# A change to a kernel

A Trainium2 kernel in Tile. Each change is traced through the code before it is run; then its result is given, and at the end why.

## The inputs

From the reference program:

~~~python
D_MODEL = 1024
BATCH = 1
SEQ = 512
DEPTH = 1
HEAD_DIM = 64
ROPE_DIM = HEAD_DIM // 4
ROPE_THETA = 500000.0
NORM_EPS = 1e-6
ATTN_SCALE = HEAD_DIM ** -0.5
NSA_HEADS = 8
NSA_GROUPS = 2
NSA_REP = NSA_HEADS // NSA_GROUPS
CMP_LEN = 32
CMP_STRIDE = 16
CMP_HIDDEN = 256
SEL_BLOCK = 64
SEL_TOPN = 8
WINDOW = 512
WIN_QBLOCK = 128
NSA_QCHUNK = 64
MOBA_HEADS = 8
MOBA_BLOCK = 256
MOBA_TOPK = 3
MOBA_QCHUNK = 16
PAD_MULT = 256
D_FF = ((-(-8 * D_MODEL // 3)) + 255) // 256 * 256
PLE_DIM = 256
IN_SPLITS = ((NSA_HEADS * HEAD_DIM,) + (NSA_GROUPS * HEAD_DIM,) * 6 + (3 * NSA_HEADS,)
             + (MOBA_HEADS * HEAD_DIM,) * 3 + (D_MODEL, D_MODEL))
IN_COLS = sum(IN_SPLITS)
IN_CUTS = tuple(int(c) for c in np.cumsum(IN_SPLITS)[:-1])
kernel_name = 'hybrid_nsa_moba_swiglu_ple'
_drawn_inputs = setup_inputs
def setup_inputs(seed: int = 0) -> dict:
    key = jax.random.key(seed)
    ks = jax.random.split(key, 25)
    def normal(k, shape, scale):
        return jax.random.normal(k, shape, jnp.float32) * scale
    def gain(k, n):
        return 1.0 + 0.1 * jax.random.normal(k, (DEPTH, n), jnp.float32)
    L, dh = DEPTH, HEAD_DIM
    nsa_w, moba_w = NSA_HEADS * dh, MOBA_HEADS * dh
    return {
        'x': normal(ks[0], (BATCH, SEQ, D_MODEL), 1.0),
        'p': normal(ks[1], (DEPTH, BATCH, SEQ, PLE_DIM), 1.0),
        'positions': jnp.tile(jnp.arange(SEQ, dtype=jnp.int32)[None, :], (BATCH, 1)),
        'g_mix': gain(ks[2], D_MODEL),
        'w_in': normal(ks[3], (L, D_MODEL, IN_COLS), D_MODEL ** -0.5),
        'nsa_q_gain': gain(ks[4], dh),
        'nsa_kc_gain': gain(ks[5], dh),
        'nsa_ks_gain': gain(ks[6], dh),
        'nsa_kw_gain': gain(ks[7], dh),
        'nsa_pe_k': normal(ks[8], (L, CMP_LEN, dh), 0.1),
        'nsa_pe_v': normal(ks[9], (L, CMP_LEN, dh), 0.1),
        'nsa_ck_w1': normal(ks[10], (L, CMP_LEN * dh, CMP_HIDDEN), (CMP_LEN * dh) ** -0.5),
        'nsa_ck_w2': normal(ks[11], (L, CMP_HIDDEN, dh), CMP_HIDDEN ** -0.5),
        'nsa_cv_w1': normal(ks[12], (L, CMP_LEN * dh, CMP_HIDDEN), (CMP_LEN * dh) ** -0.5),
        'nsa_cv_w2': normal(ks[13], (L, CMP_HIDDEN, dh), CMP_HIDDEN ** -0.5),
        'moba_q_gain': gain(ks[14], dh),
        'moba_k_gain': gain(ks[15], dh),
        'w_up_nsa': normal(ks[16], (L, nsa_w, D_MODEL), nsa_w ** -0.5),
        'w_up_moba': normal(ks[17], (L, moba_w, D_MODEL), moba_w ** -0.5),
        'w_out': normal(ks[18], (L, D_MODEL, D_MODEL), D_MODEL ** -0.5),
        'g_ffn': gain(ks[19], D_MODEL),
        'w_ffn_in': normal(ks[20], (L, D_MODEL, 2 * D_FF), D_MODEL ** -0.5),
        'w_ffn_out': normal(ks[21], (L, D_FF, D_MODEL), D_FF ** -0.5),
        'g_ple': gain(ks[22], D_MODEL),
        'w_ple_gate': normal(ks[23], (L, D_MODEL, D_MODEL), D_MODEL ** -0.5),
        'w_ple_proj': normal(ks[24], (L, PLE_DIM, D_MODEL), PLE_DIM ** -0.5),
    }
def setup_inputs(seed=0):
    import zlib
    import numpy as np
    out = dict(_drawn_inputs(seed))
    spreads = {}
    factors = {'nsa_q_gain': 7.878,
     'nsa_kc_gain': 8.0,
     'nsa_ks_gain': 8.0,
     'nsa_kw_gain': 8.0,
     'nsa_pe_k': 8.0,
     'nsa_pe_v': 4.021,
     'moba_q_gain': 7.311,
     'moba_k_gain': 7.804,
     'g_ple': 3.466}
    for name, (base, spread) in spreads.items():
        noise = np.random.default_rng([zlib.crc32(name.encode()), seed]).standard_normal(out[name].shape)
        drawn = base * np.exp(spread * noise) if base else spread * noise
        out[name] = __import__('jax').numpy.asarray(drawn.astype(out[name].dtype))
    for name, factor in factors.items():
        out[name] = (out[name] * factor).astype(out[name].dtype)
    return out
~~~

## The kernel

This version passes the check below.

~~~python
from contextlib import ExitStack
import numpy as np
import concourse.bass as bass
import concourse.tile as tile
from concourse import mybir
from concourse._compat import with_exitstack
from concourse.masks import make_identity
F32 = mybir.dt.float32
F32R = mybir.dt.float32r
I32 = mybir.dt.int32
AF = mybir.ActivationFunctionType
OP = mybir.AluOpType
AX = mybir.AxisListType
PSUM = bass.MemoryType.PSUM
S = 512
D = 1024
KT = D // 128
QT = S // 128
DH = 64
DFF = 2816
NF = DFF // 128
EPS = 1e-6
NCMP = 32
CH = 256
BIG = 1.0e30
INV_FREQ = [float.fromhex(v) for v in (
    "0x1.0000000000000p+0", "0x1.8d275e0000000p-3", "0x1.3411900000000p-5", "0x1.ddee9c0000000p-8",
    "0x1.72ba440000000p-10", "0x1.1f91f00000000p-12", "0x1.be21880000000p-15", "0x1.5a0f4e0000000p-17")]
TWO_PI_PARTS = (6.25, 0.033203125, -1.78813934326171875e-05, -2.0e-09)
def split_two_pi():
    from fractions import Fraction
    rest = Fraction(6283185307179586476925286766559, 10 ** 30)
    parts = []
    for _ in range(6):
        e = 0
        while rest * 2 ** e < 32:
            e += 1
        q = int(rest * 2 ** e)
        parts.append(float(Fraction(q, 2 ** e)))
        rest -= Fraction(q, 2 ** e)
    return parts
class Weights:
    def __init__(self, nc, pool, units):
        self.nc, self.pool, self.units = nc, pool, units
        self.raw, self.done = {}, {}
        self.n_raw = self.n_split = self.n_get = 0
        self.low_on_pool = False
    def load(self, upto):
        while self.n_raw < min(upto, len(self.units)):
            i = self.n_raw
            src, n = self.units[i][1], self.units[i][2]
            t = self.pool.tile([128, 1024], F32, name=f"wr{i}", tag="wr", bufs=3)
            for a, b in self.pieces(i, n):
                self.nc.sync.dma_start(t[:, a:b], src[:, a:b])
            self.raw[i] = t
            self.n_raw += 1
    def pieces(self, i, n):
        return [(0, n // 2), (n // 2, n)] if i == 0 else [(0, n)]
    def split(self, upto):
        while self.n_split < min(upto, len(self.units)):
            i = self.n_split
            self.load(i + 1)
            n = self.units[i][2]
            t = self.raw.pop(i)
            h = self.pool.tile([128, 1024], F32R, name=f"wh{i}", tag="wh", bufs=2)
            l = self.pool.tile([128, 1024], F32R, name=f"wl{i}", tag="wl", bufs=2)
            eng = self.nc.gpsimd if self.low_on_pool else self.nc.vector
            for a, b in self.pieces(i, n):
                self.nc.scalar.activation(h[:, a:b], t[:, a:b], AF.Copy)
                eng.tensor_sub(l[:, a:b], t[:, a:b], h[:, a:b].bitcast(F32))
            self.done[i] = (h, l)
            self.n_split += 1
    def ahead(self):
        self.split(self.n_get + 1)
    def get(self, key):
        i = self.n_get
        assert self.units[i][0] == key, (self.units[i][0], key)
        self.n_get += 1
        self.split(i + 2)
        self.load(i + 5)
        return self.done.pop(i)
def run(gen):
    for _ in gen:
        pass
def weave(main, side, ratio=1.0):
    acc, alive = 0.0, True
    for _ in main:
        acc += ratio
        while acc >= 1.0 and alive:
            acc -= 1.0
            try:
                next(side)
            except StopIteration:
                alive = False
        yield
    if alive:
        yield from side
def chain(*gens):
    for g in gens:
        yield from g
@with_exitstack
def hybrid_kernel(ctx: ExitStack, tc: tile.TileContext, a, out):
    nc = tc.nc
    cp = ctx.enter_context(tc.tile_pool(name="cp", bufs=1))
    big = ctx.enter_context(tc.tile_pool(name="big", bufs=18))
    wp = ctx.enter_context(tc.tile_pool(name="wp", bufs=3))
    pp = ctx.enter_context(tc.tile_pool(name="pp", bufs=2))
    sp = ctx.enter_context(tc.tile_pool(name="sp", bufs=5))
    ps = ctx.enter_context(tc.tile_pool(name="ps", bufs=1, space=PSUM))
    if MS is not None:
        ctx.enter_context(tc.manual_schedule(engines=MS))
    V, A, G, T = nc.vector, nc.scalar, nc.gpsimd, nc.tensor
    def t8(name, dt=F32R):
        return big.tile([128, 4, 512], dt, name=name, tag="t8")
    def t2(name, dt=F32):
        return sp.tile([128, 512], dt, name=name, tag="t2")
    def t5(name, dt=F32):
        return pp.tile([128, 1280], dt, name=name, tag="t5")
    def bank(name, tag="mm", dt=F32):
        return ps.tile([128, 512], dt, name=name, tag=tag, bufs=4 if tag == "mm" else 2)
    def small(name, shape, dt=F32, bufs=2):
        return sp.tile(shape, dt, name=name, tag=name.rstrip("0123456789_"), bufs=bufs)
    units = []
    for nm, n in (("qn", 1024),):
        units += [((nm, i), a[nm][i], n) for i in range(4)]
    units += [(("kvc", i), a["kvc"][i], 1024) for i in range(2)]
    units += [(("cb", i), a["cb"][i], 512) for i in range(4)]
    hw = [(("k1", i), a["k1"][i], 1024) for i in range(4)] + [(("v1", i), a["v1"][i], 1024) for i in range(4)]
    for i in range(4):
        units += [(("cc", i), a["cc"][i], 560)] + hw[2 * i:2 * i + 2]
    units += [(("ga", i), a["ga"][i], 1024) for i in range(16)]
    for nm in ("qm", "km", "vm"):
        units += [((nm, i), a[nm][i], 1024) for i in range(4)]
    for nm, c in (("un", 4), ("um", 4), ("wo", 8), ("fi", 44)):
        units += [((nm, i), a[nm][i], 1024) for i in range(c)]
    for o in range(8):
        for j in range(3):
            n = 1024 if j < 2 else 768
            units.append((("fo", o * 3 + j), a["fo"][o][:, j * 1024:j * 1024 + n], n))
    units += [(("pj", i), a["pj"][i], 1024) for i in range(2)]
    units += [(("pg", i), a["pg"][i], 1024) for i in range(8)]
    W = Weights(nc, wp, units)
    x_in = [t8(f"xin{i}", F32) for i in range(2)]
    warm = cp.tile([128, 1], F32, name="warm")
    V.memset(warm, 0.0)
    A.activation(warm, warm, AF.Sin)
    gv = cp.tile([128, 3, KT], F32, name="gv")
    nc.sync.dma_start(gv, a["gv"])
    pos_i = cp.tile([128, 5], I32, name="pos_i")
    xh = [t8(f"xh{i}") for i in range(2)]
    xl = [t8(f"xl{i}") for i in range(2)]
    def norm_split(src, gain, h, l):
        V.tensor_scalar(h, src, gain, None, op0=OP.mult)
        V.scalar_tensor_tensor(l, src, gain, h.bitcast(F32), op0=OP.mult, op1=OP.subtract)
    ssum = cp.tile([128, 512], F32, name="ssum")
    def add_square(src, first):
        if first:
            A.activation(ssum, src, AF.Square)
        else:
            q = t2("sqx")
            A.activation(q, src, AF.Square)
            G.tensor_tensor(ssum, ssum, q, op=OP.add)
    for kt in range(KT):
        src = x_in[kt // 4][:, kt % 4, :]
        nc.sync.dma_start(src, a["xT"][kt])
        if kt == 0:
            W.load(1)
        if kt == 2:
            nc.sync.dma_start(pos_i, a["pos"])
        if kt % 2 == 1:
            W.load(min(kt // 2 + 1, 3))
        norm_split(src, gv[:, 0, kt:kt + 1], xh[kt // 4][:, kt % 4, :], xl[kt // 4][:, kt % 4, :])
        if kt == 0:
            W.split(1)
        add_square(src, kt == 0)
    ident = cp.tile([128, 128], F32, name="ident")
    make_identity(nc, ident)
    identr = cp.tile([128, 128], F32R, name="identr")
    V.tensor_copy(identr, ident)
    ones = cp.tile([128, 128], F32, name="ones")
    V.memset(ones, 1.0)
    hg = cp.tile([128, 6, DH], F32, name="hg")
    nc.sync.dma_start(hg, a["hg"].rearrange("(o h) d -> o h d", o=1).broadcast_to([128, 6, DH]))
    pe = cp.tile([128, 2, 2, 16], F32, name="pe")
    nc.sync.dma_start(pe, a["pe"])
    G.tensor_scalar(hg[:, 0], hg[:, 0], -0.125, None, op0=OP.mult)
    G.tensor_scalar(hg[:, 4], hg[:, 4], -0.125, None, op0=OP.mult)
    big_mask = cp.tile([128, 512], F32, name="big_mask")
    G.memset(big_mask, 0.0)
    G.affine_select(big_mask[:, 384:512], big_mask[:, 384:512], pattern=[[-1, 128]], base=0,
                    channel_multiplier=1, compare_op=OP.is_ge, fill=BIG)
    cmp_one = cp.tile([128, QT, NCMP], F32, name="cmp_one")
    cmp_big = cp.tile([128, QT, NCMP], F32, name="cmp_big")
    G.memset(cmp_one, 1.0)
    G.memset(cmp_big, 0.0)
    for t, f in ((cmp_one, 0.0), (cmp_big, BIG)):
        G.affine_select(t, t, pattern=[[128, QT], [-16, NCMP]], base=-31, channel_multiplier=1,
                        compare_op=OP.is_ge, fill=f)
    cs2 = cp.tile([128, 5, 16], F32, name="cs2")
    sn2 = cp.tile([128, 5, 16], F32, name="sn2")
    def rope_tables():
        pf = small("rp_", [128, 5], bufs=1)
        V.tensor_copy(pf, pos_i)
        fr = small("rf_", [128, 8], bufs=1)
        for i, f in enumerate(INV_FREQ):
            V.memset(fr[:, i:i + 1], f)
        ang = small("ra_", [128, 5, 8], bufs=1)
        for i in range(5):
            V.tensor_scalar(ang[:, i, :], fr, pf[:, i:i + 1], None, op0=OP.mult)
        kk = small("rk_", [128, 5, 8], bufs=1)
        V.tensor_scalar(kk, ang, 1.0 / (2.0 * np.pi), 12582912.0, op0=OP.mult, op1=OP.add)
        V.tensor_scalar(kk, kk, -12582912.0, None, op0=OP.add)
        for part in split_two_pi():
            V.scalar_tensor_tensor(ang, kk, -part, ang, op0=OP.mult, op1=OP.add)
        pi = 3.1415925
        V.tensor_scalar(ang, ang, pi, -pi, op0=OP.min, op1=OP.max)
        ab = small("rb_", [128, 5, 8], bufs=1)
        V.scalar_tensor_tensor(ab, ang, -1.0, ang, op0=OP.mult, op1=OP.max)
        V.tensor_scalar(ab, ab, -1.0, float(np.pi / 2), op0=OP.mult, op1=OP.add)
        A.activation(sn2[:, :, 8:16], ang, AF.Sin)
        A.activation(cs2[:, :, 0:8], ab, AF.Sin)
        G.tensor_copy(cs2[:, :, 8:16], cs2[:, :, 0:8])
        G.tensor_scalar(sn2[:, :, 0:8], sn2[:, :, 8:16], -1.0, None, op0=OP.mult)
    rope_tables()
    def rms_stats(name, want_half=True):
        b = bank(name + "b", "s")
        for i in range(QT):
            T.matmul(b[:, i:i + 1], ssum[:, i * 128:(i + 1) * 128], ones[:, 0:1], start=True, stop=True)
        ms = small("ms_", [128, QT])
        V.tensor_scalar(ms, b[:, :QT], 1.0 / D, EPS, op0=OP.mult, op1=OP.add)
        rn = cp.tile([128, QT], F32, name=name + "rn")
        G.tensor_tensor(rn, ms, half_neg[:, :QT], op=OP.pow)
        rhn = cp.tile([128, QT], F32, name=name + "rh")
        V.tensor_scalar(rhn, rn, 0.5, None, op0=OP.mult)
        c = bank(name + "c", "s")
        dg = t2("dg")
        for i in range(QT):
            V.tensor_scalar(dg[:, i * 128:(i + 1) * 128], ident, rhn[:, i:i + 1], None, op0=OP.mult)
            T.matmul(c[:, i * 128:(i + 1) * 128], ones, dg[:, i * 128:(i + 1) * 128], start=True, stop=True)
        rb = cp.tile([128, 512], F32, name="rb", tag="rb", bufs=1)
        V.tensor_copy(rb, c)
        return rb, rn, rhn
    half_neg = cp.tile([128, 8], F32, name="half_neg")
    V.memset(half_neg, -0.5)
    def xk(kt):
        return xh[kt // 4][:, kt % 4, :], xl[kt // 4][:, kt % 4, :]
    def natural(nm, n, banks):
        for u in range(4):
            wh, wl = W.get((nm, u))
            for tt in range(QT):
                sl = slice(tt * 128, (tt + 1) * 128)
                for j in range(2):
                    kt = 2 * u + j
                    h, l = xk(kt)
                    mh, ml = wh[:, j * n:(j + 1) * n], wl[:, j * n:(j + 1) * n]
                    o = banks[tt][:, :n]
                    T.matmul(o, h[:, sl], mh, start=kt == 0, stop=False)
                    T.matmul(o, h[:, sl], ml, start=False, stop=False)
                    T.matmul(o, l[:, sl], mh, start=False, stop=kt == KT - 1)
                yield
    def tmm(o, wh, wl, j, h, l, start, stop):
        sl = slice(j * 128, (j + 1) * 128)
        T.matmul(o, wh[:, sl], h, start=start, stop=False)
        T.matmul(o, wh[:, sl], l, start=False, stop=False)
        T.matmul(o, wl[:, sl], h, start=False, stop=stop)
    def ttile(key, o, kts=KT):
        wh, wl = W.get(key)
        for kt in range(KT):
            h, l = xk(kt)
            tmm(o, wh, wl, kt, h, l, kt == 0, kt == KT - 1)
            yield
    def head_norm(items, nh, np_, gain):
        n = nh * DH
        p = slice(0, np_)
        v3 = lambda t: t.rearrange("p (h d) -> p h d", d=DH)
        es = []
        et = t8("et", F32) if len(items) > 1 else None
        for k, (src, ti, rn, r2, dst) in enumerate(items):
            e = (et[:, k, :] if et is not None else t2("e"))[p, :n]
            A.activation(e, src, AF.Square)
            ss = small("ss_", [128, 8], bufs=4)
            V.tensor_reduce(ss[p, :nh], v3(e), axis=AX.X, op=OP.add)
            V.tensor_scalar(ss[p, :nh], ss[p, :nh], r2, EPS, op0=OP.mult, op1=OP.add)
            f = small("hf_", [128, 8], bufs=4)
            G.tensor_tensor(f[p, :nh], ss[p, :nh], half_neg[p, :nh], op=OP.pow)
            if rn is not None:
                V.tensor_scalar(f[p, :nh], f[p, :nh], rn, None, op0=OP.mult)
            V.tensor_tensor(v3(e), v3(src), f[p, :nh].unsqueeze(2).to_broadcast([np_, nh, DH]), op=OP.mult)
            es.append(e)
        for e, (src, ti, rn, r2, dst) in zip(es, items):
            e3 = v3(e)
            V.tensor_tensor(e3, e3, gain[p].unsqueeze(1).to_broadcast([np_, nh, DH]), op=OP.mult)
            w = t2("rope")[p]
            ra = w[:, 0:nh * 16].rearrange("p (h d) -> p h d", d=16)
            rc = w[:, 128:128 + nh * 16].rearrange("p (h d) -> p h d", d=16)
            cs = cs2[p, ti].unsqueeze(1).to_broadcast([np_, nh, 16])
            s1 = sn2[p, ti, 0:8].unsqueeze(1).to_broadcast([np_, nh, 8])
            s2 = sn2[p, ti, 8:16].unsqueeze(1).to_broadcast([np_, nh, 8])
            G.tensor_tensor(ra, e3[:, :, 0:16], cs, op=OP.mult)
            G.tensor_tensor(rc[:, :, 0:8], e3[:, :, 8:16], s1, op=OP.mult)
            G.tensor_tensor(rc[:, :, 8:16], e3[:, :, 0:8], s2, op=OP.mult)
            G.tensor_tensor(e3[:, :, 0:16], ra, rc, op=OP.add)
            A.activation(dst[:, :, 0:DH], e3, AF.Copy)
            V.tensor_sub(dst[:, :, DH:128], e3, dst[:, :, 0:DH].bitcast(F32))
    def s3(t, nh, p=128):
        return t[:p, :nh * 128].rearrange("p (h d) -> p h d", d=128)
    def put_q(b, nh, dst):
        A.activation(dst, b[:, :nh * 128].bitcast(F32).rearrange("p (h t) -> p h t", h=nh), AF.Copy)
    def put_k(b, nh, dst1, dst2):
        v = b[:, :nh * 128].bitcast(F32).rearrange("p (h t) -> p h t", h=nh)
        V.tensor_copy(dst1, v)
        A.activation(dst2[0:64], v[64:128], AF.Copy)
        A.activation(dst2[64:128], v[0:64], AF.Copy)
    def transpose_heads(st, h0, nh, put, tag, *dst):
        b = bank("tb", tag, F32R)
        for i in range(nh):
            T.transpose(b[:, i * 128:(i + 1) * 128], st[:, (h0 + i) * 128:(h0 + i + 1) * 128], identr)
        put(b, nh, *dst)
    def put_v(src, rn, dst):
        v = src.rearrange("p (h d) -> p h d", d=DH)
        A.activation(dst[:, :, 0:DH], v, AF.Copy, scale=rn)
        V.scalar_tensor_tensor(dst[:, :, DH:128], v, rn, dst[:, :, 0:DH].bitcast(F32), op0=OP.mult, op1=OP.subtract)
    tts = lambda tt: slice(tt * 128, (tt + 1) * 128)
    def norm_heads(banks, gain):
        W.ahead()
        sts, items = [], []
        for tt in range(QT):
            if tt % 2 == 0:
                two = t8("hst").rearrange("p a b -> p (a b)")
            st = two[:, (tt % 2) * 1024:(tt % 2) * 1024 + 1024]
            items.append((banks[tt], tt, rn0[:, tt:tt + 1], r20[:, tt:tt + 1], s3(st, 8)))
            sts.append(st)
        head_norm(items, 8, 128, gain)
        return sts
    def q_heads(sts, dst, tag):
        for tt in range(QT):
            for i in range(2):
                transpose_heads(sts[tt], 4 * i, 4, put_q, tag, dst[i][:, :, tts(tt)])
                yield
    nb = [bank(f"qn{t}") for t in range(QT)]
    nat_q = natural("qn", 512, nb)
    for _ in range(12):
        next(nat_q)
    rb0, rn0, rhn0 = rms_stats("st0")
    r20 = cp.tile([128, QT], F32, name="r20")
    V.tensor_tensor(r20, rn0, rn0, op=OP.mult)
    V.tensor_scalar(r20, r20, 1.0 / DH, None, op0=OP.mult)
    run(nat_q)
    QN = [t8(f"QN{i}") for i in range(2)]
    side = q_heads(norm_heads(nb, hg[:, 0]), QN, "s")
    XX = {}
    def compress_in(i, nm):
        o = bank(nm + "T", "v")
        yield from ttile(("kvc", i), o)
        kt_ = t2("kct")
        V.scalar_tensor_tensor(kt_, o, 2.0, rb0, op0=OP.mult, op1=OP.mult)
        x32 = t5("x32")
        xv = x32[:, :1024].rearrange("p (j c) -> p j c", j=16)
        G.memset(xv[:, :, 31::32], 0.0)
        for g in range(2):
            gs = slice(64 * g, 64 * g + 64)
            kv = kt_[gs].rearrange("p (c j s) -> p s j c", s=2, j=8)
            for s in range(2):
                for hf in range(2):
                    eng = V if (g * 4 + s * 2 + hf) % 2 else G
                    eng.tensor_tensor(xv[64 * s:64 * s + 64, 8 * hf:8 * hf + 8, 32 * g:32 * g + 31],
                                      kv[:, s, :, hf:hf + 31],
                                      pe[gs, i, s, 8 * hf:8 * hf + 8].unsqueeze(2).to_broadcast([64, 8, 31]),
                                      op=OP.add)
        xx = t8(nm + "xx")
        xf = xx.rearrange("p a b -> p (a b)").rearrange("p (j e c) -> p j e c", j=16, e=2)
        A.activation(xf[:, :, 0, :], xv, AF.Copy)
        V.tensor_sub(xf[:, :, 1, :], xv, xf[:, :, 0, :].bitcast(F32))
        XX[nm] = xx
        yield
    yield_all = weave(chain(compress_in(0, "k"), compress_in(1, "v")), side, 0.8)
    run(yield_all)
    KN = [t8("KN1"), t8("KN2")]
    VN = t8("VN")
    gsig = cp.tile([128, QT, 24], F32, name="gsig")
    def kv_chunk(banks, i, gain):
        W.ahead()
        ks = t5("kst", F32R)
        items = []
        for tt in range(QT):
            b = banks[tt]
            items.append((b[:, 0:128], tt, rn0[:, tt:tt + 1], r20[:, tt:tt + 1],
                          s3(ks[:, tt * 256:(tt + 1) * 256], 2)))
            put_v(b[:, 128:256], rn0[:, tt:tt + 1],
                  VN[:, tt, :].rearrange("p (h d) -> p h d", d=128)[:, 2 * i:2 * i + 2, :])
            if i == 1:
                tg = small("tg_", [128, 24])
                A.activation(tg, b[:, 256:280], AF.Tanh, scale=rhn0[:, tt:tt + 1])
                V.tensor_scalar(gsig[:, tt, :], tg, 0.5, 0.5, op0=OP.mult, op1=OP.add)
        head_norm(items, 2, 128, gain)
        return ks
    def k_put(ks, i, tag):
        for tt in range(QT):
            st = ks[:, tt * 256:(tt + 1) * 256]
            transpose_heads(st, 0, 2, put_k, tag, KN[0][:, 2 * i:2 * i + 2, tts(tt)], KN[1][:, 2 * i:2 * i + 2, tts(tt)])
            yield
    nb = [bank(f"cb{t}") for t in range(QT)]
    run(natural("cb", 256, nb))
    side_b = k_put(kv_chunk(nb, 0, hg[:, 2]), 0, "mm")
    hid = {}
    def hidden(nm):
        xf = XX.pop(nm).rearrange("p a b -> p (a b)").rearrange("p (j c) -> p j c", j=16)
        o = bank(nm + "hid")
        for u in range(4):
            wh, wl = W.get((nm + "1", u))
            for j in range(4):
                T.matmul(o[:, :CH], xf[:, 4 * u + j], wh[:, j * CH:(j + 1) * CH], start=u + j == 0, stop=False)
                T.matmul(o[:, :CH], xf[:, 4 * u + j], wl[:, j * CH:(j + 1) * CH], start=False, stop=u * j == 9)
                if j % 2:
                    yield
        tmp = t2("htmp")
        A.activation(tmp[0:64, :CH], o[64:128, :CH], AF.Copy)
        z = t2("hz")
        V.tensor_tensor(z[0:64, :CH], o[0:64, :CH], tmp[0:64, :CH], op=OP.add)
        A.activation(tmp[0:64, :CH], z[0:64, :CH], AF.Tanh, scale=0.5)
        V.scalar_tensor_tensor(z[0:64, :CH], tmp[0:64, :CH], 1.0, z[0:64, :CH], op0=OP.add, op1=OP.mult)
        hid[nm] = z
    KC = cp.tile([128, 2, 64], F32R, name="KC")
    MI = t8("MI").rearrange("p a b -> p (a b)")
    VC = MI[:, 0:1024].rearrange("p (h d) -> p h d", d=128)
    w2h = MI[:, 1024:1280].rearrange("p (i m d) -> p i m d", i=2, m=2)
    w2l = MI[:, 1280:1536].rearrange("p (i m d) -> p i m d", i=2, m=2)
    w2r = t2("w2r")[:, :256].rearrange("p (i m d) -> p i m d", i=2, m=2)
    nc.sync.dma_start(w2r, a["w2"])
    A.activation(w2h, w2r, AF.Copy)
    V.tensor_sub(w2l, w2r, w2h.bitcast(F32))
    G.memset(VC.bitcast(F32), 0.0)
    def cmp_kv(i, nm):
        b = bank(nm + "t2")
        z = hid.pop(nm)
        for m in range(2):
            T.transpose(b[:, m * 64:(m + 1) * 64], z[0:64, m * 128:(m + 1) * 128], ident[0:64, 0:64])
        hs = MI[:, 1536 + 256 * i:1792 + 256 * i].rearrange("p (m e c) -> p m e c", m=2, e=2)
        bv = b[:, :128].rearrange("p (m c) -> p m c", m=2)
        A.activation(hs[:, :, 0, :], bv, AF.Copy, scale=0.5)
        V.scalar_tensor_tensor(hs[:, :, 1, :], bv, 0.5, hs[:, :, 0, :].bitcast(F32), op0=OP.mult, op1=OP.subtract)
        yield
        o = bank(nm + "o2")
        for m in range(2):
            st = hs[:, m].rearrange("p e c -> p (e c)")
            T.matmul(o[:, :DH], st, w2h[:, i, m], start=m == 0, stop=False)
            T.matmul(o[:, :DH], st, w2l[:, i, m], start=False, stop=m == 1)
        tmp = small("ct_", [64, DH])
        A.activation(tmp, o[64:128, :DH], AF.Copy)
        kc = small("kc_", [64, DH])
        V.tensor_tensor(kc, o[0:64, :DH], tmp, op=OP.add)
        yield
        if nm == "k":
            st = s3(t2("kcs", F32R), 1, 64)
            head_norm([(kc, 4, None, 1.0 / DH, st)], 1, 64, hg[:, 1])
            yield
            b = bank("kcT", "mm", F32R)
            T.transpose(b[:, 0:64], st[:, 0, :], identr[0:64, 0:64])
            v = b[:, 0:64].bitcast(F32)
            V.tensor_copy(KC[:, 0], v)
            A.activation(KC[0:64, 1], v[64:128], AF.Copy)
            A.activation(KC[64:128, 1], v[0:64], AF.Copy)
        else:
            st = t2("vcs", F32R)[0:64, 0:128]
            A.activation(st[:, 0:DH], kc, AF.Copy)
            V.tensor_sub(st[:, DH:128], kc, st[:, 0:DH].bitcast(F32))
            for h in range(8):
                g, hh = divmod(h, 4)
                A.activation(VC[32 * hh:32 * hh + 32, h, :], st[32 * g:32 * g + 32, :].bitcast(F32), AF.Copy)
        yield
    nb = [bank(f"cc{t}", "s" if t < 2 else "v") for t in range(QT)]
    nat = natural("cc", 280, nb)
    hid_g = chain(hidden("k"), hidden("v"))
    for u in range(4):
        for _ in range(4):
            next(nat)
            next(side_b, None)
            next(hid_g, None)
    run(chain(nat, hid_g))
    side_c = k_put(kv_chunk(nb, 1, hg[:, 3]), 1, "mm")
    GT = []
    def gates(i0, i1):
        for i in range(i0, i1):
            o = bank("ga")
            yield from ttile(("ga", i), o)
            z = t2("gz")
            V.tensor_tensor(z, o, rb0, op=OP.mult)
            if i % 4 == 0:
                GT.append(t8(f"GT{i}", F32))
            A.activation(GT[i // 4][:, i % 4, :], z, AF.Tanh)
    PCH = t8("PC")
    def cmp_scores():
        for qt in range(QT):
            b = bank("sc")
            for h in range(8):
                o = b[:, h * NCMP:(h + 1) * NCMP]
                g = h // 4
                q = QN[h // 4][:, h % 4, tts(qt)]
                T.matmul(o, q, KC[:, 0, g * NCMP:(g + 1) * NCMP], start=True, stop=False)
                T.matmul(o, q, KC[:, 1, g * NCMP:(g + 1) * NCMP], start=False, stop=True)
            d = t2("cd")
            dv = d[:, :256].rearrange("p (h c) -> p h c", h=8)
            V.tensor_tensor(dv, b[:, :256].rearrange("p (h c) -> p h c", h=8),
                            cmp_big[:, qt].unsqueeze(1).to_broadcast([128, 8, NCMP]), op=OP.add)
            m = small("cm_", [128, 8])
            V.tensor_reduce(m, dv, axis=AX.X, op=OP.min)
            V.tensor_tensor(dv, dv, m.unsqueeze(2).to_broadcast([128, 8, NCMP]), op=OP.subtract)
            A.activation(d[:, :256], d[:, :256], AF.Exp, scale=-1.0)
            G.tensor_tensor(dv, dv, cmp_one[:, qt].unsqueeze(1).to_broadcast([128, 8, NCMP]), op=OP.mult)
            s = small("cu_", [128, 8])
            V.tensor_reduce(s, dv, axis=AX.X, op=OP.add)
            V.tensor_scalar(s, s, 1e-30, None, op0=OP.max)
            V.reciprocal(s, s)
            V.tensor_tensor(s, s, gsig[:, qt, 0:24:3], op=OP.mult)
            V.tensor_tensor(dv, dv, s.unsqueeze(2).to_broadcast([128, 8, NCMP]), op=OP.mult)
            yield
            pt = bank("pc")
            for g in range(2):
                T.transpose(pt[:, g * 128:(g + 1) * 128], d[:, g * 128:(g + 1) * 128], ident)
            pv_ = pt[:, 0:256].rearrange("p (g t) -> p g t", g=2)
            A.activation(PCH[:, 0:2, tts(qt)], pv_, AF.Copy)
            V.tensor_sub(PCH[:, 2:4, tts(qt)], pv_, PCH[:, 0:2, tts(qt)].bitcast(F32))
            yield
    YN = {}
    def finish_head(pv, h, dst, ybuf):
        tmp = t2("yt")
        A.activation(tmp[0:64], pv[64:128], AF.Copy)
        if h % 2 == 0:
            ybuf[0] = t2("yf")
        y = ybuf[0]
        V.tensor_tensor(y[64 * (h % 2):64 * (h % 2) + 64], pv[0:64], tmp[0:64], op=OP.add)
        if h % 2:
            A.activation(dst[0][:, h // 2, :], y, AF.Copy)
            V.tensor_sub(dst[1][:, h // 2, :], y, dst[0][:, h // 2, :].bitcast(F32))
    P_OFF = [0, 128, 384, 768]
    def attention(jobs, Q, dst):
        prev = None
        ybuf = [None]
        pv = [None]
        def score(job, st, qt):
            n = 128 * (qt + 1)
            b = bank("sb", "s")
            q = Q[job["h"] // 4][:, job["h"] % 4, tts(qt)]
            T.matmul(b[:, :n], q, job["k1"][:, :n], start=True, stop=False)
            T.matmul(b[:, :n], q, job["k2"][:, :n], start=False, stop=True)
            p = st["p"][:, P_OFF[qt]:P_OFF[qt] + n]
            V.tensor_tensor_reduce(out=p, in0=b[:, :n], in1=big_mask[:, 512 - n:512], op0=OP.add, op1=OP.min,
                                   scale=1.0, scalar=3.0e38, accum_out=st["m"][:, qt:qt + 1])
            A.activation(p, p, AF.Exp, bias=st["m"][:, qt:qt + 1], scale=-1.0, accum_out=st["s"][:, qt:qt + 1])
        def normalize(job, st):
            s = st["s"]
            V.tensor_scalar(s, s, 1e-30, None, op0=OP.max)
            V.reciprocal(s, s)
            if job["gate"] is not None:
                V.tensor_tensor(s, s, job["gate"], op=OP.mult)
            for qt in range(QT):
                n = 128 * (qt + 1)
                p = st["p"][:, P_OFF[qt]:P_OFF[qt] + n]
                V.tensor_scalar(p, p, s[:, qt:qt + 1], None, op0=OP.mult)
        def turn(job, st, kb):
            b = bank("pt")
            for qt in range(kb, QT):
                T.transpose(b[:, tts(qt)], st["p"][:, P_OFF[qt] + kb * 128:P_OFF[qt] + kb * 128 + 128], ident)
            ph, pl = t2("ph", F32R), t2("pl", F32R)
            v = b[:, kb * 128:]
            A.activation(ph[:, kb * 128:], v, AF.Copy)
            V.tensor_sub(pl[:, kb * 128:], v, ph[:, kb * 128:].bitcast(F32))
            st["ph", kb], st["pl", kb] = ph, pl
        def apply(job, st, kb):
            if job["first"] and kb == 0:
                pv[0] = bank("pv", "v")
            o = pv[0][:, kb * 128:]
            T.matmul(o, job["v"](kb), st.pop(("ph", kb))[:, kb * 128:], start=job["first"] and kb == 0, stop=False)
            T.matmul(o, job["v"](kb), st.pop(("pl", kb))[:, kb * 128:], start=False,
                     stop=job["last"] and kb == QT - 1)
            if job["last"] and kb == QT - 2 and job["cmp"] is not None:
                vc, ph, pl = job["cmp"]
                T.matmul(pv[0], vc, ph, start=False, stop=False)
                T.matmul(pv[0], vc, pl, start=False, stop=False)
        for i in range(len(jobs) + 1):
            cur = None
            if i < len(jobs):
                cur = (jobs[i], {"p": t5("p"), "m": small("am_", [128, QT]), "s": small("as_", [128, QT])})
                score(*cur, 3)
                yield
                score(*cur, 2)
                yield
            if prev:
                turn(*prev, 0)
                yield
            if cur:
                score(*cur, 1)
                yield
            if prev:
                turn(*prev, 1)
                apply(*prev, 0)
                yield
            if cur:
                score(*cur, 0)
                normalize(*cur)
                yield
            if prev:
                turn(*prev, 2)
                apply(*prev, 1)
                yield
                turn(*prev, 3)
                apply(*prev, 2)
                yield
                apply(*prev, 3)
                if prev[0]["last"]:
                    finish_head(pv[0], prev[0]["h"], dst, ybuf)
                yield
            prev = cur
    jobs = []
    for h in range(8):
        g, hh = divmod(h, 4)
        for kind in range(2):
            kvh = 2 * kind + g
            jobs.append(dict(
                h=h, first=kind == 0, last=kind == 1, k1=KN[0][:, kvh, :], k2=KN[1][:, kvh, :],
                v=lambda kb, kvh=kvh: VN[:, kb, kvh * 128:(kvh + 1) * 128],
                gate=gsig[:, :, 3 * h + 1 + kind],
                cmp=(VC[:, h, :], PCH[:, g, :], PCH[:, 2 + g, :])))
    YN = [t8("YNh"), t8("YNl")]
    cmp_side = chain(side_c, weave(cmp_kv(0, "k"), cmp_kv(1, "v")), cmp_scores())
    W.low_on_pool = True
    run(weave(weave(attention(jobs, QN, YN), gates(0, 16), 0.9), cmp_side, 1.0))
    W.low_on_pool = False
    QM = [t8(f"QM{i}") for i in range(2)]
    def k_heads(sts):
        for tt in range(QT):
            for i in range(2):
                transpose_heads(sts[tt], 4 * i, 4, put_k, "s", KM[i][0][:, :, tts(tt)], KM[i][1][:, :, tts(tt)])
                yield
    nb = [bank(f"qm{t}") for t in range(QT)]
    run(natural("qm", 512, nb))
    side = q_heads(norm_heads(nb, hg[:, 4]), QM, "mm")
    nb = [bank(f"km{t}", "s" if t < 2 else "v") for t in range(QT)]
    run(weave(natural("km", 512, nb), side, 0.9))
    sts = norm_heads(nb, hg[:, 5])
    KM = [[t8(f"KM{i}{j}") for j in range(2)] for i in range(2)]
    side = k_heads(sts)
    nb = [bank(f"vm{t}") for t in range(QT)]
    run(weave(natural("vm", 512, nb), side, 0.9))
    VM = [t8(f"VM{i}") for i in range(2)]
    for tt in range(QT):
        for i in range(2):
            put_v(nb[tt][:, i * 256:(i + 1) * 256], rn0[:, tt:tt + 1],
                  VM[i][:, tt, :].rearrange("p (h d) -> p h d", d=128))
    jobs = []
    for h in range(8):
        i, hh = divmod(h, 4)
        jobs.append(dict(
            h=h, first=True, last=True, k1=KM[i][0][:, hh, :], k2=KM[i][1][:, hh, :],
            v=lambda kb, i=i, hh=hh: VM[i][:, kb, hh * 128:(hh + 1) * 128], gate=None, cmp=None))
    YM = [t8("YMh"), t8("YMl")]
    def up(nm, Y, done, kts=(0, 1, 2, 3)):
        for i in range(4):
            wh, wl = W.get((nm, i))
            for j in range(2):
                o = bank(nm + "o")
                for kt in range(4):
                    tmm(o, wh, wl, j * 4 + kt, Y[0][:, kt, :], Y[1][:, kt, :], kt == 0, kt == 3)
                    yield
                done(2 * i + j, o)
    def up_nsa_done(o, b):
        t = GT[o // 4][:, o % 4, :]
        V.scalar_tensor_tensor(t, t, 1.0, b, op0=OP.add, op1=OP.mult)
    W.low_on_pool = True
    run(weave(attention(jobs, QM, YM), up("un", YN, up_nsa_done), 0.42))
    W.low_on_pool = False
    MH = [t8(f"MH{i}") for i in range(2)]
    ML = [t8(f"ML{i}") for i in range(2)]
    def up_moba_done(o, b):
        ta = GT[o // 4][:, o % 4, :]
        tb = GT[2 + o // 4][:, o % 4, :]
        V.scalar_tensor_tensor(tb, tb, 1.0, b, op0=OP.add, op1=OP.mult)
        G.tensor_tensor(ta, ta, tb, op=OP.add)
        h, l = MH[o // 4][:, o % 4, :], ML[o // 4][:, o % 4, :]
        A.activation(h, ta, AF.Copy)
        V.tensor_sub(l, ta, h.bitcast(F32))
    run(up("um", YM, up_moba_done))
    X2 = [t8(f"X2{i}", F32) for i in range(2)]
    for i in range(2):
        nc.sync.dma_start(X2[i], a["xT"][4 * i:4 * i + 4].rearrange("k p t -> p k t"))
    xh = [t8(f"x2h{i}") for i in range(2)]
    xl = [t8(f"x2l{i}") for i in range(2)]
    def residual(o, b, scale, gi):
        t = X2[o // 4][:, o % 4, :]
        V.scalar_tensor_tensor(t, b, scale, t, op0=OP.mult, op1=OP.add)
        norm_split(t, gv[:, gi, o:o + 1], xh[o // 4][:, o % 4, :], xl[o // 4][:, o % 4, :])
        add_square(t, o == 0)
    mk = lambda kt: (MH[kt // 4][:, kt % 4, :], ML[kt // 4][:, kt % 4, :])
    w01 = [W.get(("wo", o)) for o in range(2)]
    b01 = [bank("wob") for o in range(2)]
    for kts in (range(6), range(6, 8)):
        for o in range(2):
            for kt in kts:
                tmm(b01[o], *w01[o], kt, *mk(kt), kt == 0, kt == 7)
    for o in range(2):
        residual(o, b01[o], 0.5, 1)
    for o in range(2, 8):
        wh, wl = W.get(("wo", o))
        b = bank("wob")
        for kt in range(8):
            tmm(b, wh, wl, kt, *mk(kt), kt == 0, kt == 7)
        residual(o, b, 0.5, 1)
    HH = [t8(f"HH{i}") for i in range(6)]
    HL = [t8(f"HL{i}") for i in range(6)]
    for m in range(NF):
        bg, bu = bank("fg"), bank("fu")
        if m == 0:
            w0 = W.get(("fi", 0))
            w1 = W.get(("fi", 1))
            for kt in range(7):
                tmm(bg, *w0, kt, *xk(kt), kt == 0, False)
            for kt in range(7):
                tmm(bu, *w1, kt, *xk(kt), kt == 0, False)
            tmm(bg, *w0, 7, *xk(7), False, True)
            tmm(bu, *w1, 7, *xk(7), False, True)
            rb1, _, _ = rms_stats("st1")
        else:
            for b, i in ((bg, 0), (bu, 1)):
                wh, wl = W.get(("fi", 2 * m + i))
                for kt in range(KT):
                    tmm(b, wh, wl, kt, *xk(kt), kt == 0, kt == KT - 1)
        zg, th, u = t2("zg"), t2("th"), t2("u")
        V.tensor_tensor(zg, bg, rb1, op=OP.mult)
        A.activation(th, zg, AF.Tanh)
        V.scalar_tensor_tensor(u, bu, 2.0, rb1, op0=OP.mult, op1=OP.mult)
        V.scalar_tensor_tensor(zg, th, 1.0, zg, op0=OP.add, op1=OP.mult)
        G.tensor_tensor(u, zg, u, op=OP.mult)
        h, l = HH[m // 4][:, m % 4, :], HL[m // 4][:, m % 4, :]
        A.activation(h, u, AF.Copy)
        V.tensor_sub(l, u, h.bitcast(F32))
    xh = [t8(f"x3h{i}") for i in range(2)]
    xl = [t8(f"x3l{i}") for i in range(2)]
    for o in range(8):
        b = bank("fob")
        for j in range(3):
            wh, wl = W.get(("fo", 3 * o + j))
            for k in range(8 if j < 2 else 6):
                kt = 8 * j + k
                tmm(b, wh, wl, k, HH[kt // 4][:, kt % 4, :], HL[kt // 4][:, kt % 4, :], kt == 0, kt == NF - 1)
        residual(o, b, 1.0, 2)
    pin = t5("pin")[:, :1024]
    nc.sync.dma_start(pin.rearrange("p (k t) -> p k t", k=2), a["pT"].rearrange("k p t -> p k t"))
    PI = t8("PI")
    A.activation(PI[:, 0:2, :], pin.rearrange("p (k t) -> p k t", k=2), AF.Copy)
    V.tensor_sub(PI[:, 2:4, :], pin.rearrange("p (k t) -> p k t", k=2), PI[:, 0:2, :].bitcast(F32))
    PP = [t8(f"PP{i}", F32) for i in range(2)]
    for i in range(2):
        wh, wl = W.get(("pj", i))
        for j in range(4):
            b = bank("pjb")
            for kt in range(2):
                tmm(b, wh, wl, 2 * j + kt, PI[:, kt, :], PI[:, 2 + kt, :], kt == 0, kt == 1)
            A.activation(PP[i][:, j, :], b, AF.Copy)
    rb2, _, _ = rms_stats("st2")
    for o in range(8):
        wh, wl = W.get(("pg", o))
        b = bank("pgb")
        for kt in range(KT):
            tmm(b, wh, wl, kt, *xk(kt), kt == 0, kt == KT - 1)
        z = t2("pz")
        V.tensor_tensor(z, b, rb2, op=OP.mult)
        A.activation(z, z, AF.Tanh)
        V.scalar_tensor_tensor(z, z, 1.0, PP[o // 4][:, o % 4, :], op0=OP.add, op1=OP.mult)
        y = t2("po")
        V.scalar_tensor_tensor(y, z, 0.5, X2[o // 4][:, o % 4, :], op0=OP.mult, op1=OP.add)
        nc.sync.dma_start(out[o], y)
MS = None
def layout(i):
    f = lambda t: np.ascontiguousarray(t)
    c = f
    def nat(w):
        n = w.shape[1]
        return f(w.reshape(4, 2, 128, n).transpose(0, 2, 1, 3).reshape(4, 128, 2 * n))
    def tra(w):
        k, m = w.shape
        return f(w.reshape(k // 128, 128, m // 128, 128).transpose(2, 1, 0, 3).reshape(m // 128, 128, k))
    def grp(t, n):
        m, p, k = t.shape
        return f(t.reshape(m // n, n, p, k).transpose(0, 2, 1, 3).reshape(m // n, p, n * k))
    w = i["w_in"][0]
    g0 = 1304 + 1536
    fi = tra(i["w_ffn_in"][0])
    pos = i["positions"][0]
    cend = np.minimum(np.arange(NCMP) * 16 + 31, S - 1)
    pos5 = np.concatenate([pos.reshape(QT, 128).T, np.tile(pos[cend], 4)[:, None]], axis=1)
    def pet(p):
        t = p[0].reshape(16, 2, DH).transpose(2, 1, 0)
        return np.concatenate([t, t], axis=0)
    return dict(
        xT=f(i["x"][0].T.reshape(KT, 128, S)),
        pT=f(i["p"][0, 0].T.reshape(2, 128, S)),
        pos=f(pos5),
        gv=f(np.stack([i[n][0].reshape(KT, 128).T for n in ("g_mix", "g_ffn", "g_ple")], axis=1)),
        hg=f(np.concatenate([i[n] for n in ("nsa_q_gain", "nsa_kc_gain", "nsa_ks_gain", "nsa_kw_gain",
                                            "moba_q_gain", "moba_k_gain")], axis=0)),
        pe=f(np.stack([pet(i["nsa_pe_k"]), pet(i["nsa_pe_v"])], axis=1)),
        qn=nat(w[:, 0:512]),
        kvc=tra(w[:, 512:768]),
        cb=nat(w[:, 768:1024]),
        cc=nat(w[:, 1024:1304]),
        qm=nat(w[:, 1304:1816]),
        km=nat(w[:, 1816:2328]),
        vm=nat(w[:, 2328:2840]),
        ga=tra(w[:, g0:g0 + 2048]),
        k1=f(i["nsa_ck_w1"][0].reshape(4, 4, 128, CH).transpose(0, 2, 1, 3).reshape(4, 128, 4 * CH)),
        v1=f(i["nsa_cv_w1"][0].reshape(4, 4, 128, CH).transpose(0, 2, 1, 3).reshape(4, 128, 4 * CH)),
        w2=f(np.stack([i[n][0].reshape(2, 128, DH) for n in ("nsa_ck_w2", "nsa_cv_w2")]).transpose(2, 0, 1, 3)),
        un=grp(tra(i["w_up_nsa"][0]), 2),
        um=grp(tra(i["w_up_moba"][0]), 2),
        wo=tra(i["w_out"][0]),
        fi=f(fi.reshape(2, NF, 128, D).transpose(1, 0, 2, 3).reshape(2 * NF, 128, D)),
        fo=tra(i["w_ffn_out"][0]),
        pj=grp(tra(i["w_ple_proj"][0]), 4),
        pg=tra(i["w_ple_gate"][0]),
    )
def kernel(**inputs):
    import concourse.bacc as bacc
    from concourse.bass_utils import run_bass_kernel_spmd
    arrays = layout({k: np.asarray(v) for k, v in inputs.items()})
    nc = bacc.Bacc("TRN2", target_bir_lowering=False, num_devices=1)
    args = {k: nc.dram_tensor(k, v.shape, mybir.dt.from_np(v.dtype), kind="ExternalInput").ap()
            for k, v in arrays.items()}
    out = nc.dram_tensor("out", (KT, 128, S), F32, kind="ExternalOutput").ap()
    with tile.TileContext(nc) as tc:
        hybrid_kernel(tc, args, out)
    r = run_bass_kernel_spmd(nc, [arrays], core_ids=[0])
    y = r.results[0]["out"].reshape(D, S).T
    return np.ascontiguousarray(y).reshape(1, S, D)
~~~

## The check

Each version is built for the chip and then run in the instruction-level simulator with its race detector on. The run must end, and the outputs must be finite and agree with the reference within bounds. A version can fail by a data race, a semaphore race, a deadlock, NaN or inf, wrong values, a read of memory that it has not written, or a refusal by the build. The simulator fills memory that was never written with NaN and refuses most reads of bytes that still belong to an earlier tile. Tile gives a tile its slot at its first write; tiles of one tag take their slots in the order in which the code first writes them, while other ready work may be reordered; a deadlock over slots is found when the kernel is built. The race detector takes semaphore waits and drains, with what follows from them, as order. Queue order serves between TensorE's matmuls and transposes, except in the row-tile case below; on another engine it does not order a compute instruction's write after an earlier compute instruction's read, whatever the distance. It also counts as data races, when nothing orders them, two engines on one PSUM bank and 32-partition quadrant, reads included; two matmuls from different row tiles of one tiling mode into one bank and quadrant; and two Pool instructions in which different Q7 cores both read or both write the same 16 partitions, the cores being counted from each operand's start partition. A wait on an engine's compute instruction covers its earlier compute instructions. Most reads of SBUF or PSUM bytes last written under another tensor's name are refused, padding included.

## Change 1, to the kernel above

~~~diff
--- before.py
+++ after.py
@@ -95,6 +95,10 @@
         yield
     if alive:
         yield from side
+def delay(gen, n):
+    for _ in range(n):
+        yield
+    yield from gen
 def chain(*gens):
     for g in gens:
         yield from g
@@ -373,8 +377,7 @@
         V.tensor_sub(xf[:, :, 1, :], xv, xf[:, :, 0, :].bitcast(F32))
         XX[nm] = xx
         yield
-    yield_all = weave(chain(compress_in(0, "k"), compress_in(1, "v")), side, 0.8)
-    run(yield_all)
+    run(chain(compress_in(0, "k"), compress_in(1, "v")))
     KN = [t8("KN1"), t8("KN2")]
     VN = t8("VN")
     gsig = cp.tile([128, QT, 24], F32, name="gsig")
@@ -400,7 +403,7 @@
             transpose_heads(st, 0, 2, put_k, tag, KN[0][:, 2 * i:2 * i + 2, tts(tt)], KN[1][:, 2 * i:2 * i + 2, tts(tt)])
             yield
     nb = [bank(f"cb{t}") for t in range(QT)]
-    run(natural("cb", 256, nb))
+    run(weave(natural("cb", 256, nb), delay(side, 2), 1.0))
     side_b = k_put(kv_chunk(nb, 0, hg[:, 2]), 0, "mm")
     hid = {}
     def hidden(nm):
@@ -474,7 +477,8 @@
     for u in range(4):
         for _ in range(4):
             next(nat)
-            next(side_b, None)
+            if u > 1:
+                next(side_b, None)
             next(hid_g, None)
     run(chain(nat, hid_g))
     side_c = k_put(kv_chunk(nb, 1, hg[:, 3]), 1, "mm")
@@ -622,9 +626,10 @@
                 gate=gsig[:, :, 3 * h + 1 + kind],
                 cmp=(VC[:, h, :], PCH[:, g, :], PCH[:, 2 + g, :])))
     YN = [t8("YNh"), t8("YNl")]
-    cmp_side = chain(side_c, weave(cmp_kv(0, "k"), cmp_kv(1, "v")), cmp_scores())
+    cmp_side = chain(weave(cmp_kv(0, "k"), cmp_kv(1, "v")), cmp_scores())
     W.low_on_pool = True
-    run(weave(weave(attention(jobs, QN, YN), gates(0, 16), 0.9), cmp_side, 1.0))
+    run(weave(gates(0, 1), delay(side_c, 4)))
+    run(weave(weave(attention(jobs, QN, YN), gates(1, 16), 0.85), cmp_side, 0.75))
     W.low_on_pool = False
     QM = [t8(f"QM{i}") for i in range(2)]
     def k_heads(sts):
@@ -636,12 +641,12 @@
     run(natural("qm", 512, nb))
     side = q_heads(norm_heads(nb, hg[:, 4]), QM, "mm")
     nb = [bank(f"km{t}", "s" if t < 2 else "v") for t in range(QT)]
-    run(weave(natural("km", 512, nb), side, 0.9))
+    run(weave(natural("km", 512, nb), delay(side, 8)))
     sts = norm_heads(nb, hg[:, 5])
     KM = [[t8(f"KM{i}{j}") for j in range(2)] for i in range(2)]
     side = k_heads(sts)
     nb = [bank(f"vm{t}") for t in range(QT)]
-    run(weave(natural("vm", 512, nb), side, 0.9))
+    run(weave(natural("vm", 512, nb), delay(side, 8)))
     VM = [t8(f"VM{i}") for i in range(2)]
     for tt in range(QT):
         for i in range(2):
~~~

### Trace

1. The hunks, in order.
   - `delay(gen, n)`: a new generator of n empty yields, then `gen`. It touches no memory.
   - `run(chain(compress_in...))`: the QN transposes (`side`, tag `s`) leave this weave.
   - `weave(natural("cb"...), delay(side, 2), 1.0)`: they go here, beside four `mm` banks.
   - `if u > 1: next(side_b, None)`: the K transposes (tag `mm`, t5 tile `kst`, writing KN) start at u = 2.
   - `cmp_side` loses `side_c`, which is woven with `gates(0, 1)` before attention. Ratios become 0.85 and 0.75, with `gates(1, 16)`.
   - `km` and `vm`: the side is delayed 8 steps, ratio 1.0.

2. Step counts of `natural`. Its `yield` sits in the `tt` loop, so it yields 16 times (this agrees with `for _ in range(12): next(nat_q)` covering three weights). `q_heads` yields 8 times. In `cb`, side calls 1 and 2 are empty, calls 3 to 10 emit the transposes, and call 11 meets StopIteration. QN is therefore fully written in code order before `kv_chunk(nb, 0, ...)`. `weave` ends with `yield from side` in any case.

3. Does the longer life of the two `hst` tiles exhaust the 18 t8 slots? First writes are xin, xh and xl (6), et, hst (2), kxx, vxx, QN (2): 13 in all, with both xin and et already finished. `hst` ends in the `cb` weave, before VN, the next et, MI and KN. The later peak in NSA attention is xh/xl 4, QN 2, KN 2, VN 1, MI 1, PC 1, GT 4, YN 2 = 17. This fits.

4. Banks in `cb`: the four `cb` tiles take `mm` after the four `qn` tiles, whose last reads are in `norm_heads`, emitted earlier. `q_heads` takes `s`, where only `st0b` and `st0c` came before, both read in `rms_stats`. `compress_in` uses `v`. No tile waits on a later dependent instruction.

5. Does removing `side` from `compress_in` take away a wait that Pool relied on? `side` consists of `T.transpose` and `A.activation`. The Pool adds there wait on `kt_`, written by VectorE, which did not come through `side`. Their order and operands stay as they were. The QN copies now depend on the same transposes, with Tile making those semaphores.

6. The `cc` loop. With u = 0 and 1, eight calls go to `nat` and `hid_g` only. At u = 2, tt = 0: nat call 9, side_b call 1 (tb0), hid call 9 (tail of `hidden("k")`, then `vhid` opens). The `mm` order becomes khid, tb0, vhid, tb1, tb2, tb3. The fifth tile, tb2, needs one slot back; khid's tail reads are already emitted at call 9, and tb0's `put_k` too. The 4 side_b steps end at u = 2, tt = 3, so KN for kinds 0 is complete. `W.get` order is not altered, because side_b fetches no weights.

7. t5 has 2 slots. `kst` of chunk 0 lives until u = 2, and `kst` of chunk 1 is written after the loop. Its last read is now before attention, so `p` of job 0 and of job 1 find free slots. Each later `p` needs the slot of two jobs back, whose last `turn` came in the preceding trip. This is settled.

8. `run(weave(gates(0, 1), delay(side_c, 4)))`. `ttile` yields 8 times; side calls 1 to 4 are empty and 5 to 8 emit the four K tiles. The `mm` tiles are ga0, tb0 to tb3. At tb3, ga0 is still held because its read comes in the ninth resume, yet tb0 has been read by `put_k`; and ga0's reading multiply does not depend on tb3. No cycle follows. The tail creates GT0 at i = 0, so `gates(1, 16)` finds `GT[0]` and `GT[i // 4]` correct. Weights ga0 to ga15 are still taken in order.

9. During this, `hz` of k and v hold two of the five t2 slots until `cmp_kv`. The tiles first written in between are four `rope` tiles and the new `gz`, each read within its own block, so they rotate through the three others. Can `gz` block? Its reader is the Tanh emitted directly after, so no.

10. Is PCH or VC read before it is written? `cmp_side` now has 4 + 8 = 12 steps: `weave(cmp_kv...)` yields 4 times and `cmp_scores` 8. At ratio 0.75 the calls after attention step n are floor(0.75n): 1 at n = 2, 4 at n = 6, 5 at n = 7, 12 at n = 16. Attention takes 4 steps for i = 0 and 9 for i = 1 (steps 5 to 13). For i = 2, steps 14 to 22, `turn(*prev, 3); apply(*prev, 2)` with job 1 is step 21, where `job["cmp"]` is read. Step 21 comes after 16, so all 512 columns of PCH, and VC, are written. Job 1 first reads KN kinds 1 at step 5; side_c has finished beforehand. `gsig` is written in `kv_chunk(nb, 1, ...)`.

11. t2 in attention at the new phase. `hz` of both ends at n = 2. `kcs` spans n = 4 to 6, before `ph0` and `pl0` at n = 7. `d` lives from n = 7 to 8, 10 to 11, 12 to 14 and 15 to 16. Step 9 holds 4 t2 tiles with no `d`. Step 11 holds ph1, pl1, ph2, pl2 and `d`: five exactly, then `apply(1)` frees two before any `gz` or the next `d`. Step 12 holds four, then ph3, pl3, `d`. `yf` starts at step 22, after the last `d`. Later, yf + 4 = 5, and `gz` follows the `apply`. Emission order never needs a sixth slot.

12. Gate count: 15 × 8 = 120 yields plus a tail. Attention has 4 + 135 + 5 = 144 steps, times 0.85 about 122; a leftover would be drained by `yield from side`. GT is complete before `up_nsa_done`.

13. `km`: 8 empty calls, then 8 transposes into `mm`, exactly 16 calls, done before `norm_heads(nb, hg[:, 5])`. The km banks in `s`/`v` are separate. `vm`: KM first writes with xh/xl 4, GT 4, YN 2, QM 2, hst 2, KM 4 = 18, equal to the limit; et is finished by then, and VM is written after the run, when `hst` is released. The delay does not raise this sum.

14. Weighing: no read is moved before its writer and no tag needs a slot held by a dependent later instruction. The riskiest access is the `apply` read of PCH at step 21, closed by the twelfth `cmp_side` call at step 16; next is the five-slot t2 moment at step 11, closed by `apply(*prev, 1)`. The forecast is that the version passes.

Verdict before the run: it passes the check (chance of passing: 90 in 100).

### Result

The version passed the check.

## Why change 1 passed

A near version read memory that it had not written, or went out of bounds:

~~~text
RuntimeError: Attempt to read data for sbuf tensor PC_1142 (id: 183) accessed memory that's potentially conflicting with
  - et_368 (line 118, id: 67)
~~~

From that version to this one:

~~~diff
--- before.py
+++ after.py
@@ -630,5 +630,5 @@
     W.low_on_pool = True
     run(weave(gates(0, 1), delay(side_c, 4)))
-    run(weave(weave(attention(jobs, QN, YN), gates(1, 16), 0.85), cmp_side, 0.6))
+    run(weave(weave(attention(jobs, QN, YN), gates(1, 16), 0.85), cmp_side, 0.75))
     W.low_on_pool = False
     QM = [t8(f"QM{i}") for i in range(2)]
~~~

The tightest place is `apply`: with `job["last"] and kb == QT - 2` it reads `PCH[:, g, :]`, all 512 columns. Job 1 gets there at attention step 21 (4 steps for i = 0, 9 for i = 1, then the eighth of i = 2). The last 128 columns are written by the twelfth `cmp_side` call: 4 from `cmp_kv`, 8 from `cmp_scores`. `weave` resumes the side after the main step, so that call must follow step 20 or an earlier one.

At ratio 0.75, exact in binary, it follows step 16, and the line `run(weave(weave(attention(jobs, QN, YN), gates(1, 16), 0.85), cmp_side, 0.75))` keeps the write first in code.

At 0.6 plain arithmetic gives 12 calls after step 20. In floating point, however, `acc` is just under 1.0 after steps 5, 10, 15 and 20, so `acc >= 1.0` misses each time. Eleven calls are done after step 20, and the twelfth follows step 21, after the read. The message fits: a read of `PC_1142` met bytes of `et_368`, the earlier t8 tile in that slot. It names no columns; the last 128 are likely.

The deciding rule comes from the code and the message: Tile orders a read after writes already emitted, and most reads of bytes still of an earlier tile are refused.

On a chip. No chip run of this version is shown, and a pass in the simulator leaves that open.

The trace in hindsight. The forecast was right. Step 10 decided it: twelve side calls, the last after attention step 16, before the read at step 21. Recounting the 144 attention steps, the 12 side calls, the 18 t8 tiles and the five t2 tiles at step 11 against the code gives the same numbers. The result settles the slot doubts of steps 3, 8, 11 and 13. Step 10 did not measure how thin the margin is in the ratio: at 0.6 the rounding of `acc` alone loses the step that is needed.

To carry over. When a producer generator is woven beside its consumer by a fractional ratio, count the main step after which its last writing call runs against the step of the first full read, running the accumulator in floating point where the exact sum lands on a whole number.
